# A change to a kernel

A Trainium2 kernel in raw Bass for eight cores. Each change is traced through the code before it is run; then its result is given, and at the end why.

## The reference

~~~python
import math
import jax, jax.numpy as jnp
from jax import lax
import numpy as np
D_MODEL = 1024
BATCH = 32
SEQ = 2048
DEPTH = 1
A_WIDTH = D_MODEL
A_HEADS = 8
A_HEAD_DIM = A_WIDTH // A_HEADS
CHUNK = 128
B_WIDTH = D_MODEL // 2
B_GROUP = 16
B_GROUPS = B_WIDTH // B_GROUP
STATE = 64
DT_MIN = 1e-3
DT_MAX = 1e-1
EPS = 1e-6
IN_COLS = 3 * A_WIDTH + 2 * B_WIDTH + 2 * D_MODEL
SPLITS = (A_WIDTH, 2 * A_WIDTH, 3 * A_WIDTH, 3 * A_WIDTH + B_WIDTH,
          3 * A_WIDTH + 2 * B_WIDTH, 3 * A_WIDTH + 2 * B_WIDTH + D_MODEL)
kernel_name = "hybrid_gmlp_s5_gated_block"
def rmsnorm(x, g):
    xf = x.astype(jnp.float32)
    y = xf * lax.rsqrt(jnp.mean(xf * xf, axis=-1, keepdims=True) + EPS)
    return (y * g.astype(jnp.float32)).astype(x.dtype)
def layernorm(x, g, b):
    xf = x.astype(jnp.float32)
    mu = jnp.mean(xf, axis=-1, keepdims=True)
    xc = xf - mu
    y = xc * lax.rsqrt(jnp.mean(xc * xc, axis=-1, keepdims=True) + EPS)
    return (y * g.astype(jnp.float32) + b.astype(jnp.float32)).astype(x.dtype)
def gmlp_spatial_gating(u, v, ln_g, ln_b, w_s, b_s):
    bsz, seq, _ = v.shape
    v = layernorm(v, ln_g, ln_b)
    vc = v.reshape(bsz, seq // CHUNK, CHUNK, A_HEADS, A_HEAD_DIM)
    causal = jnp.tril(jnp.ones((CHUNK, CHUNK), dtype=bool))
    w = jnp.where(causal[None], w_s, 0)
    mixed = jnp.einsum('hts,bcshd->bcthd', w, vc) + jnp.transpose(b_s)[:, :, None]
    return u * mixed.reshape(bsz, seq, A_WIDTH)
def s5_scan(xb, lam_re, lam_im, log_dt, b_re, b_im, c_re, c_im, d_skip):
    bsz, seq, _ = xb.shape
    f32 = jnp.float32
    u = xb.astype(f32).reshape(bsz, seq, B_GROUPS, B_GROUP)
    dt = jnp.exp(log_dt.astype(f32))[:, None]
    lr = lam_re.astype(f32)
    li = lam_im.astype(f32)
    mag = jnp.exp(lr * dt)
    ab_re = mag * jnp.cos(li * dt)
    ab_im = mag * jnp.sin(li * dt)
    den = lr * lr + li * li
    nr = ab_re - 1.0
    ni = ab_im
    k_re = ((nr * lr + ni * li) / den)[..., None]
    k_im = ((ni * lr - nr * li) / den)[..., None]
    br = b_re.astype(f32)
    bi = b_im.astype(f32)
    bb_re = k_re * br - k_im * bi
    bb_im = k_re * bi + k_im * br
    bu_re = jnp.einsum('gph,bsgh->bsgp', bb_re, u)
    bu_im = jnp.einsum('gph,bsgh->bsgp', bb_im, u)
    a_re = jnp.broadcast_to(ab_re[None, None], (1, seq, B_GROUPS, STATE))
    a_im = jnp.broadcast_to(ab_im[None, None], (1, seq, B_GROUPS, STATE))
    def combine(e1, e2):
        ar1, ai1, br1, bi1 = e1
        ar2, ai2, br2, bi2 = e2
        return (ar1 * ar2 - ai1 * ai2,
                ar1 * ai2 + ai1 * ar2,
                ar2 * br1 - ai2 * bi1 + br2,
                ar2 * bi1 + ai2 * br1 + bi2)
    _, _, h_re, h_im = lax.associative_scan(combine, (a_re, a_im, bu_re, bu_im), axis=1)
    y = (jnp.einsum('ghp,bsgp->bsgh', c_re.astype(f32), h_re)
         - jnp.einsum('ghp,bsgp->bsgh', c_im.astype(f32), h_im))
    y = y.reshape(bsz, seq, B_WIDTH) + d_skip.astype(f32) * xb.astype(f32)
    return y.astype(xb.dtype)
def setup_inputs(seed: int = 0) -> dict:
    key = jax.random.key(seed)
    ks = jax.random.split(key, 24)
    f32 = jnp.float32
    nrm = lambda k, shape, scale: (jax.random.normal(k, shape, f32) * scale)
    n_idx = jnp.arange(STATE, dtype=f32)
    lam_re = -0.5 + nrm(ks[7], (DEPTH, B_GROUPS, STATE), 0.01)
    lam_im = math.pi * n_idx[None, None, :] + nrm(ks[8], (DEPTH, B_GROUPS, STATE), 0.01)
    log_dt = jax.random.uniform(ks[9], (DEPTH, B_GROUPS), f32,
                                math.log(DT_MIN), math.log(DT_MAX))
    b_scale = (B_GROUP ** -0.5) / math.sqrt(2.0)
    c_scale = (STATE ** -0.5)
    return {
        "x": nrm(ks[0], (BATCH, SEQ, D_MODEL), 1.0),
        "norm_gain": 1.0 + nrm(ks[1], (DEPTH, D_MODEL), 0.01),
        "w_in": nrm(ks[2], (DEPTH, D_MODEL, IN_COLS), D_MODEL ** -0.5),
        "a_ln_gain": 1.0 + nrm(ks[3], (DEPTH, A_WIDTH), 0.01),
        "a_ln_bias": nrm(ks[4], (DEPTH, A_WIDTH), 0.01),
        "a_spatial": nrm(ks[5], (DEPTH, A_HEADS, CHUNK, CHUNK), CHUNK ** -0.5),
        "a_spatial_bias": 1.0 + nrm(ks[6], (DEPTH, A_HEADS, CHUNK), 0.1),
        "w_a_down": nrm(ks[10], (DEPTH, A_WIDTH, D_MODEL), A_WIDTH ** -0.5),
        "lambda_re": lam_re,
        "lambda_im": lam_im,
        "log_dt": log_dt,
        "b_re": nrm(ks[11], (DEPTH, B_GROUPS, STATE, B_GROUP), b_scale),
        "b_im": nrm(ks[12], (DEPTH, B_GROUPS, STATE, B_GROUP), b_scale),
        "c_re": nrm(ks[13], (DEPTH, B_GROUPS, B_GROUP, STATE), c_scale),
        "c_im": nrm(ks[14], (DEPTH, B_GROUPS, B_GROUP, STATE), c_scale),
        "d_skip": nrm(ks[15], (DEPTH, B_WIDTH), 1.0),
        "w_glu": nrm(ks[16], (DEPTH, B_WIDTH, 2 * B_WIDTH), B_WIDTH ** -0.5),
        "w_b_down": nrm(ks[17], (DEPTH, B_WIDTH, D_MODEL), B_WIDTH ** -0.5),
        "w_out": nrm(ks[18], (DEPTH, D_MODEL, D_MODEL), D_MODEL ** -0.5),
        "final_gain": 1.0 + nrm(ks[19], (D_MODEL,), 0.01),
    }
def reference(x, norm_gain, w_in, a_ln_gain, a_ln_bias, a_spatial, a_spatial_bias, w_a_down,
              lambda_re, lambda_im, log_dt, b_re, b_im, c_re, c_im, d_skip, w_glu, w_b_down,
              w_out, final_gain):
    h = x
    for l in range(DEPTH):
        xn = rmsnorm(h, norm_gain[l])
        proj = jnp.einsum('bsd,dc->bsc', xn, w_in[l])
        u_a, v_a, z_a, x_b, z_b, g_a, g_b = jnp.split(proj, SPLITS, axis=-1)
        y_a = gmlp_spatial_gating(jax.nn.gelu(u_a), jax.nn.gelu(v_a), a_ln_gain[l], a_ln_bias[l],
                                  a_spatial[l], a_spatial_bias[l])
        y_a = jnp.einsum('bsc,cd->bsd', y_a * jax.nn.silu(z_a), w_a_down[l])
        y_b = s5_scan(x_b, lambda_re[l], lambda_im[l], log_dt[l], b_re[l], b_im[l],
                      c_re[l], c_im[l], d_skip[l])
        glu_p, glu_q = jnp.split(jnp.einsum('bsc,ce->bse', jax.nn.gelu(y_b), w_glu[l]), 2, axis=-1)
        y_b = glu_p * jax.nn.sigmoid(glu_q)
        y_b = jnp.einsum('bsc,cd->bsd', y_b * jax.nn.silu(z_b), w_b_down[l])
        merged = jax.nn.sigmoid(g_a) * y_a + jax.nn.sigmoid(g_b) * y_b
        h = h + jnp.einsum('bsd,de->bse', merged, w_out[l])
    return rmsnorm(h, final_gain)
~~~

## The kernel

This version passes the check below. Parts that the changes do not touch are left out, as marked.

~~~python
import itertools
import numpy as np
from contextlib import ExitStack
import concourse.bass as bass
import concourse.mybir as mybir
from concourse.bass_utils import run_bass_kernel_spmd
F32 = mybir.dt.float32
BF16 = mybir.dt.bfloat16
AF = mybir.ActivationFunctionType
ALU = mybir.AluOpType
NCORES = 8
D = 1024
TOK = 8192
ST = 512
NST = TOK // ST
EPS = 1e-6
NR = 10
NR0 = 6
SEQ_ST = 2048 // ST
L = 4
NB = ST // L
class Buf:
    def __init__(self, name=""):
        self.name = name
        self.writers = []
        self.readers = []
        self.phase_deps = []
        self.sem = None
        self.dma_cnt = 0
class Ins:
    __slots__ = ("eng", "fn", "deps", "signal", "idx", "is_dma", "sembuf", "semval", "cnt")
    def __init__(self, eng, fn, idx, is_dma=False):
        self.eng = eng
        self.fn = fn
        self.deps = []
        self.signal = False
        self.idx = idx
        self.is_dma = is_dma
        self.sembuf = None
        self.semval = 0
        self.cnt = 0
ENGS = ("pe", "act", "dve", "pool", "sp")
class Prog:
    def __init__(self, nc):
        self.nc = nc
        self.streams = {e: [] for e in ENGS}
        self.n = 0
        self.stack = ExitStack()
        self.dmas_since_barrier = []
        self.out_stores = []
    def sbuf(self, name, shape, dtype):
        return self.stack.enter_context(self.nc.sbuf_tensor(name, list(shape), dtype))
    def psum(self, name, shape, dtype=F32):
        return self.stack.enter_context(self.nc.psum_tensor(name, list(shape), dtype))
    def _reduce(self, deps):
        best = {}
        for d in deps:
            key = ("dma", id(d.sembuf)) if d.is_dma else d.eng
            if key not in best or best[key].idx < d.idx:
                best[key] = d
        return list(best.values())
    def op(self, eng, fn, reads=(), writes=(), dma=False, sembuf=None, deps=()):
        ins = Ins(eng, fn, self.n, is_dma=dma)
        self.n += 1
        dl = list(deps)
        for b in reads:
            dl.extend(b.writers)
        for b in writes:
            if b.readers:
                b.phase_deps = self._reduce(b.readers + b.writers)
                b.readers = []
                b.writers = []
            dl.extend(b.phase_deps)
        dl = [d for d in self._reduce(dl) if d is not ins]
        for d in dl:
            d.signal = True
        ins.deps = dl
        for b in reads:
            b.readers.append(ins)
        for b in writes:
            b.writers.append(ins)
        if dma:
            sb = sembuf if sembuf is not None else (writes[0] if writes else reads[0])
            ins.sembuf = sb
            sb.dma_cnt += 1
            ins.semval = 16 * sb.dma_cnt
            self.dmas_since_barrier.append(ins)
        self.streams[eng].append(ins)
        return ins
    def barrier(self):
        last = []
        for e in ENGS:
            for ins in reversed(self.streams[e]):
                if not ins.is_dma and ins.fn is not None:
                    last.append(ins)
                    break
        deps = self._reduce(last + self.dmas_since_barrier)
        self.dmas_since_barrier = []
        for e in ENGS:
            self.op(e, None, deps=deps)
    def finalize(self):
        nc = self.nc
        st = self.stack
        engsem = {e: st.enter_context(nc.semaphore("s_" + e)) for e in ENGS}
        for e in ENGS:
            for ins in self.streams[e]:
                if ins.is_dma and ins.sembuf.sem is None:
                    ins.sembuf.sem = st.enter_context(nc.semaphore("d%d" % ins.idx))
# ... lines 109 to 117 left out
        def run(engname):
            def body(eng):
                waited = {}
                for ins in self.streams[engname]:
                    for d in ins.deps:
# ... lines 123 to 126 left out
                        k = id(sem)
                        if waited.get(k, 0) >= val:
                            continue
                        waited[k] = val
# ... lines 131 to 144 left out
    def close(self):
        self.stack.close()
BLK_U, BLK_V, BLK_ZA, BLK_XB, BLK_ZB, BLK_GA, BLK_GB = 0, 4, 8, 12, 14, 16, 20
BLK_AD, BLK_GLU, BLK_BD, BLK_WO = 24, 28, 32, 36
NBLK = 40
SEQ = ([BLK_XB, BLK_XB + 1] + list(range(BLK_V, BLK_V + 4)) + list(range(BLK_U, BLK_U + 4)) + list(range(BLK_ZA, BLK_ZA + 4))
# ... lines 151 to 154 left out
POS = {b: i for i, b in enumerate(SEQ)}
SPK_A, SPK_B, SPK_C = 214, 512, 512
SPK = SPK_A + SPK_B + SPK_C
def build_program(nst=NST):
    nc = bass.Bass("TRN2", target_bir_lowering=False)
    dt = lambda name, shape, dtype=F32, kind="ExternalInput": nc.dram_tensor(name, list(shape), dtype, kind=kind).ap()
    x_d = dt("x", [TOK, D])
    xT_d = dt("xT", [NST, 128, 8, ST])
    y_d = dt("y", [TOK, D], kind="ExternalOutput")
    wall = dt("wall", [NBLK, 128, 2048])
    spk_d = dt("spk", [128, SPK])
    a_spatial = dt("a_spatial", [128, 8, 128])
    a_sbias = dt("a_spatial_bias", [8, 128])
    final_gain = dt("final_gain", [D])
    wsc = dt("wsc", [NBLK, 128, 2048], BF16, kind="Internal")
    rsd = dt("rsd", [2, 128, 4], kind="Internal")
    P = Prog(nc)
    op = P.op
    WsT = P.sbuf("WsT", [128, 8, 128], BF16)
    TB = P.sbuf("TB", [128, 8, 128], F32)
# ... lines 175 to 177 left out
    EC = P.sbuf("EC", [128, 16, NB + 1], F32)
    ES = P.sbuf("ES", [128, 16, NB + 1], F32)
    RHO = P.sbuf("RHO", [128, 16], F32)
    WS = P.sbuf("WS", [128, 4, L, 2, 128], BF16)
    VV = P.sbuf("VV", [128, 16, L, 2, 32], BF16)
# ... lines 183 to 185 left out
    SM_N = SPK_A + 128 + 288 + 160 + 256
# ... lines 187 to 218 left out
    hsh = P.sbuf("hsh", [128, 16, 2, NB], BF16)
# ... lines 220 to 240 left out
    SCR_N = 6144
# ... lines 242 to 248 left out
    bank = lambda i: psA[:, 512 * i:512 * (i + 1)]
    rr = {"b": 0}
    def next_bank():
        i = rr["b"] % 4
        rr["b"] += 1
        return i
    b_in, b_c, b_wt, b_lg, b_bri = [Buf() for _ in range(5)]
    s5f = s5b[:].rearrange("p i c -> p (i c)")
    gzf = gusz[:].rearrange("p h t -> p (h t)").bitcast(F32)
    hsf = hsh[:].rearrange("p q r c -> p (q r c)").bitcast(F32)
    tgf = tga[:].rearrange("p h t -> p (h t)").bitcast(F32)
    LR, LI, LDT, DS = sm[:, 0:16], sm[:, 16:32], sm[:, 32:48], sm[:, 48:52]
    idf, MB, HM = sm[:, 76:204], sm[:, 204:212], sm[:, 212:214]
    ones = sm[:, SPK_A:SPK_A + 128]
    so = {"o": SPK_A + 128}
    def t16(n=16):
        o = so["o"]
        so["o"] += n
        assert so["o"] <= SM_N
        return sm[:, o:o + n]
    BR, BI, BBR, BBI = [s5f[:, 256 * i:256 * i + 256] for i in range(4)]
    U1, U2, PU1, PU2 = [s5f[:, 256 * i:256 * i + 256] for i in range(4, 8)]
    CTr, CTi = xin[0][:, 0:256], xin[0][:, 256:512]
    BmR, NBmI = xin[1][:, 0:512], xin[1][:, 512:1024]
    Wm = [[a[:, 1024 * i + 512 * r:1024 * i + 512 * r + 512] for r in range(2)] for a in (tgf, hsf) for i in range(2)]
    E1, E2 = ost
    VT1, VT2 = E1[:, 0:256], E1[:, 256:512]
    VP = [[E2[:, 512 * i + 256 * r:512 * i + 256 * r + 256] for r in range(2)] for i in range(2)]
    WT = xq[0].rearrange("p a t -> p (a t)")
    b_wblk = [Buf("wblk%d" % i) for i in range(NBLK)]
    B_a = Buf("s5a")
    def tt(eng, out, a, b, o, reads=(), w=None):
        w = B_a if w is None else w
        op(eng, lambda e: e.tensor_tensor(out=out, in0=a, in1=b, op=o), reads=[w] + list(reads), writes=[w])
    def act(out, in_, func, scale=1.0):
        op("act", lambda e: e.activation(out=out, in_=in_, func=func, scale=scale), reads=[b_in, B_a], writes=[B_a])
    def tsc(out, a, s1, s2, o0, o1):
        op("dve", lambda e: e.tensor_scalar(out=out, in0=a, scalar1=s1, scalar2=s2, op0=o0, op1=o1),
           reads=[b_in, B_a], writes=[B_a])
    DT, X1, MAG, TH, RH, SN, CS, SH, T1, T2, T3, AR, AI, NRr, DEN, RDEN, KR, KI = [t16() for _ in range(18)]
    PWR, PWI = t16(80), t16(80)
    v3 = lambda a: a.rearrange("p (q h) -> p q h", q=16)
    g3 = lambda a: a.rearrange("p (q c) -> p q c", q=16)
    pw = lambda a, n: a[:, 16 * n:16 * n + 16]
    def csquare(c, s):
        tt("dve", T1, c, c, ALU.mult)
        tt("dve", T2, s, s, ALU.mult)
        tt("dve", T3, c, s, ALU.mult)
        tt("dve", c, T1, T2, ALU.subtract)
        tsc(s, T3, 2.0, None, ALU.mult, ALU.bypass)
    def s5_small():
        op("dve", lambda e: e.memset(mhalf[:], -0.5), writes=[b_mh])
        act(DT, LDT, AF.Exp)
        tt("dve", X1, LR, DT, ALU.mult, [b_in])
        tt("dve", TH, LI, DT, ALU.mult, [b_in])
        act(MAG, X1, AF.Exp)
        act(RH, X1, AF.Exp, float(L))
        act(SN, TH, AF.Sin, 1.0 / 16.0)
        act(SH, TH, AF.Sin, 1.0 / 32.0)
        tt("dve", T1, SH, SH, ALU.mult)
        tsc(CS, T1, -2.0, 1.0, ALU.mult, ALU.add)
        for _ in range(4):
            csquare(CS, SN)
        tt("dve", AR, MAG, CS, ALU.mult)
        tt("dve", AI, MAG, SN, ALU.mult)
    B_m = Buf("bm")
    def release(bufs):
        last = [P.streams[e][-1] for e in ("dve", "act", "pool", "pe")]
        for b in bufs:
            b.readers += last
    def quanta_w():
        tsc(NRr, AR, -1.0, None, ALU.add, ALU.bypass)
        tt("dve", T1, LR, LR, ALU.mult)
        tt("dve", T2, LI, LI, ALU.mult)
        tt("dve", DEN, T1, T2, ALU.add)
        op("dve", lambda e: e.reciprocal(out=RDEN, in_=DEN), reads=[B_a], writes=[B_a])
        yield
        tt("dve", T1, NRr, LR, ALU.mult)
        tt("dve", T2, AI, LI, ALU.mult)
        tt("dve", T3, T1, T2, ALU.add)
        tt("dve", KR, T3, RDEN, ALU.mult)
        yield
        tt("dve", T1, AI, LR, ALU.mult)
        tt("dve", T2, NRr, LI, ALU.mult)
        tt("dve", T3, T1, T2, ALU.subtract)
        tt("dve", KI, T3, RDEN, ALU.mult)
        yield
        bq = lambda a, n=16: a.unsqueeze(2).to_broadcast([128, 16, n])
        tt("dve", v3(U1), v3(BR), bq(KR), ALU.mult, [b_bri])
        tt("dve", v3(U2), v3(BI), bq(KI), ALU.mult, [b_bri])
        tt("dve", v3(BBR), v3(U1), v3(U2), ALU.subtract)
        yield
        tt("dve", v3(U1), v3(BI), bq(KR), ALU.mult)
        tt("dve", v3(U2), v3(BR), bq(KI), ALU.mult)
        tt("dve", v3(BBI), v3(U1), v3(U2), ALU.add)
        yield
        op("dve", lambda e: e.memset(pw(PWR, 0), 1.0), writes=[B_a])
        op("dve", lambda e: e.memset(pw(PWI, 0), 0.0), writes=[B_a])
        op("dve", lambda e: e.tensor_copy(out=pw(PWR, 1), in_=AR), reads=[B_a], writes=[B_a])
        op("dve", lambda e: e.tensor_copy(out=pw(PWI, 1), in_=AI), reads=[B_a], writes=[B_a])
        m_ = 1
        while m_ < L:
            r3 = lambda a, lo, n: a[:, 16 * lo:16 * (lo + n)].rearrange("p (n q) -> p n q", n=n)
            br = pw(PWR, m_).unsqueeze(1).to_broadcast([128, m_, 16])
            bi = pw(PWI, m_).unsqueeze(1).to_broadcast([128, m_, 16])
            t1 = U1[:, 0:16 * m_].rearrange("p (n q) -> p n q", n=m_)
            t2 = U2[:, 0:16 * m_].rearrange("p (n q) -> p n q", n=m_)
            tt("dve", t1, r3(PWR, 1, m_), br, ALU.mult)
            tt("dve", t2, r3(PWI, 1, m_), bi, ALU.mult)
            tt("dve", r3(PWR, m_ + 1, m_), t1, t2, ALU.subtract)
            yield
            tt("dve", t1, r3(PWR, 1, m_), bi, ALU.mult)
            tt("dve", t2, r3(PWI, 1, m_), br, ALU.mult)
            tt("dve", r3(PWI, m_ + 1, m_), t1, t2, ALU.add)
            yield
            m_ *= 2
        csquare(CS, SN)
        yield
        csquare(CS, SN)
        yield
        w_calc(0)
        w_calc(1)
        w_calc(2)
        w_calc(3)
        op("dve", lambda e: e.memset(EC[:, :, 0:1], 1.0), writes=[b_ec])
        op("dve", lambda e: e.memset(ES[:, :, 0:1], 0.0), writes=[b_ec])
        op("dve", lambda e: e.tensor_copy(out=EC[:, :, 1:2], in_=CS.unsqueeze(2)), reads=[B_a], writes=[b_ec])
        op("dve", lambda e: e.tensor_copy(out=ES[:, :, 1:2], in_=SN.unsqueeze(2)), reads=[B_a], writes=[b_ec])
        yield
        E13, E23 = g3(E1), g3(E2)
        n = 1
        while n < NB:
            cb = EC[:, :, n:n + 1].to_broadcast([128, 16, n])
            sb = ES[:, :, n:n + 1].to_broadcast([128, 16, n])
            tt("dve", E13[:, :, 0:n], EC[:, :, 1:n + 1], cb, ALU.mult, w=b_ec)
            tt("dve", E23[:, :, 0:n], ES[:, :, 1:n + 1], sb, ALU.mult, w=b_ec)
            if n > 16:
                yield
            tt("dve", EC[:, :, n + 1:2 * n + 1], E13[:, :, 0:n], E23[:, :, 0:n], ALU.subtract, w=b_ec)
            if n >= 16:
                yield
            tt("dve", E13[:, :, 0:n], EC[:, :, 1:n + 1], sb, ALU.mult, w=b_ec)
            if n > 32:
                yield
            tt("dve", E23[:, :, 0:n], ES[:, :, 1:n + 1], cb, ALU.mult, w=b_ec)
            if n > 16:
                yield
            tt("dve", ES[:, :, n + 1:2 * n + 1], E13[:, :, 0:n], E23[:, :, 0:n], ALU.add, w=b_ec)
            n *= 2
            yield
        op("dve", lambda e: e.tensor_copy(out=RHO[:], in_=RH), reads=[B_a], writes=[b_ec])
        yield
        op("dve", lambda e: e.memset(BmR, 0.0), writes=[B_m])
        op("dve", lambda e: e.memset(NBmI, 0.0), writes=[B_m])
        for m in range(2):
            sl = slice(64 * m, 64 * m + 64)
            op("dve", lambda e, m=m, sl=sl: e.tensor_copy(out=g3(BmR)[sl, :, 16 * m:16 * m + 16], in_=v3(BBR)[sl]),
               reads=[B_a, B_m], writes=[B_m])
            op("dve", lambda e, m=m, sl=sl: e.tensor_scalar(out=g3(NBmI)[sl, :, 16 * m:16 * m + 16], in0=v3(BBI)[sl], scalar1=-1.0,
                                                          scalar2=None, op0=ALU.mult, op1=ALU.bypass),
               reads=[B_a, B_m], writes=[B_m])
        yield
    def quanta_v():
        b_vt = Buf("vt")
        b_vp = [Buf("vp0"), Buf("vp1")]
        for b in [b_vt] + b_vp:
            b.readers = list(b_ec.writers)
        kb = {}
        def k_evict(n):
            bk = kb[n]
            for T in range(4):
                i4 = bank(bk)[:, 64 * T:64 * T + 64].rearrange("p (s o) -> p s o", s=4).unsqueeze(2).to_broadcast([128, 4, 2, 16])
                m4 = MB.rearrange("p (s m) -> p s m", s=4).unsqueeze(3).to_broadcast([128, 4, 2, 16])
                v4 = lambda a: a.rearrange("p (s m o) -> p s m o", s=4, m=2)
                if n == 0:
                    KT = VT1[:, 0:128]
                    op("dve", lambda e, i4=i4, m4=m4, KT=KT, v4=v4: e.tensor_tensor(out=v4(KT), in0=i4, in1=m4, op=ALU.mult),
                       reads=[b_bank[bk], b_in], writes=[b_vt])
                    op("dve", lambda e, T=T, KT=KT: e.scalar_tensor_tensor(out=Kc[:, T, 0, :], in0=idf, scalar=DS[:, T:T + 1], in1=KT,
                                                                          op0=ALU.mult, op1=ALU.add), reads=[b_vt, b_in], writes=[b_kc])
                else:
                    op("dve", lambda e, T=T, n=n, i4=i4, m4=m4, v4=v4: e.tensor_tensor(out=v4(Kc[:, T, n, :]), in0=i4, in1=m4, op=ALU.mult),
                       reads=[b_bank[bk], b_in], writes=[b_kc])
        for n in range(L + 1):
            pr = pw(PWR, n).unsqueeze(2).to_broadcast([128, 16, 16])
            pi = pw(PWI, n).unsqueeze(2).to_broadcast([128, 16, 16])
            (VPr, VPi), bv = VP[n % 2], b_vp[n % 2]
            def vtt(out, a, b, o, reads, w):
                op("dve", lambda e: e.tensor_tensor(out=v3(out), in0=v3(a), in1=b, op=o), reads=reads, writes=[w])
            vtt(VT1, CTr, pr, ALU.mult, [b_c, B_a], b_vt)
            vtt(VT2, CTi, pi, ALU.mult, [b_c, B_a], b_vt)
            vtt(VPr, VT1, v3(VT2), ALU.subtract, [b_vt], bv)
            yield
            if n >= 1:
                k_evict(n - 1)
            vtt(VT1, CTr, pi, ALU.mult, [b_c, B_a], b_vt)
            vtt(VT2, CTi, pr, ALU.mult, [b_c, B_a], b_vt)
            vtt(VPi, VT1, v3(VT2), ALU.add, [b_vt], bv)
            yield
            if n >= 1:
                for m in range(2):
                    sl = slice(64 * m, 64 * m + 64)
                    for r in range(2):
                        op("act", lambda e, j=n - 1, m=m, sl=sl, r=r, src=(VPr, VPi)[r]: e.activation(
                            out=VV[sl, :, j, r, 16 * m:16 * m + 16], in_=v3(src)[sl], func=AF.Copy, scale=(1.0, -1.0)[r]),
                           reads=[bv], writes=[b_vv])
            if n < L:
                bk = kb[n] = next_bank()
                for T in range(4):
                    o, o2 = slice(128 * T, 128 * T + 128), slice(64 * T, 64 * T + 64)
                    op("pe", lambda e, o=o, o2=o2, bk=bk, VPr=VPr: e.matmul(bank(bk)[:, o2], lhsT=BmR[:, o], rhs=VPr[:, o2], start=True, stop=False,
                                                                           skip_group_check=True), reads=[B_m, bv], writes=[b_bank[bk]])
                    op("pe", lambda e, o=o, o2=o2, bk=bk, VPi=VPi: e.matmul(bank(bk)[:, o2], lhsT=NBmI[:, o], rhs=VPi[:, o2], start=False, stop=True,
                                                                           skip_group_check=True), reads=[B_m, bv], writes=[b_bank[bk]])
        release(b_ost + b_xin)
    op("pool", lambda e: e.memset(VV[:].rearrange("p q j r c -> p (q j r c)"), 0.0), writes=[b_vv])
    b_pu = Buf("pu")
    b_wm = [Buf("wm%d" % j) for j in range(4)]
    def w_calc(j):
        n = L - 1 - j
        Ws, bw = Wm[j], b_wm[j]
        pr = pw(PWR, n).unsqueeze(2).to_broadcast([128, 16, 16])
        pi = pw(PWI, n).unsqueeze(2).to_broadcast([128, 16, 16])
        def ptt(out, a, b, o, reads, w):
            op("pool", lambda e: e.tensor_tensor(out=out, in0=a, in1=b, op=o), reads=reads, writes=[w])
        for r, (p1, p2, o) in enumerate(((pr, pi, ALU.subtract), (pi, pr, ALU.add))):
            ptt(v3(PU1), v3(BBR), p1, ALU.mult, [B_a], b_pu)
            ptt(v3(PU2), v3(BBI), p2, ALU.mult, [B_a], b_pu)
            ptt(v3(PU1), v3(PU1), v3(PU2), o, [b_pu], b_pu)
            ptt(Ws[r].rearrange("p (q m h) -> p q m h", q=16, m=2), v3(PU1).unsqueeze(2).to_broadcast([128, 16, 2, 16]),
                HM.unsqueeze(1).unsqueeze(3).to_broadcast([128, 16, 2, 16]), ALU.mult, [b_pu, b_in], bw)
    def w_out(j):
        for r in range(2):
            bk = next_bank()
            for T in range(4):
                o = slice(128 * T, 128 * T + 128)
                op("pe", lambda e, r=r, o=o, bk=bk: e.transpose(bank(bk)[:, o], Wm[j][r][:, o], idf), reads=[b_wm[j], b_in],
                   writes=[b_bank[bk]])
            op("act", lambda e, r=r, bk=bk: e.activation(out=WS[:, :, j, r, :], in_=bank(bk).rearrange("p (T c) -> p T c", T=4), func=AF.Copy),
               reads=[b_bank[bk]], writes=[b_ws])
    def w_outs():
        for j in range(L):
            w_out(j)
            yield
        release(b_tga + b_hsh + b_s5t)
    def spatial_setup():
        op("pool", lambda e: e.affine_select(out=WT.rearrange("p (h t) -> p h t", h=8), in_=WT.rearrange("p (h t) -> p h t", h=8),
                                             pattern=[[0, 8], [1, 128]], compare_op=ALU.is_ge, fill=0.0, base=0, channel_multiplier=-1),
           reads=[b_wt], writes=[b_wt, b_xq[0]])
        for (o_, i_) in ((lngc, sm[:, 60:68]), (lnbc, sm[:, 68:76])):
            op("dve", lambda e, o_=o_, i_=i_: e.tensor_scalar(out=o_[:], in0=i_, scalar1=2.0, scalar2=None, op0=ALU.mult, op1=ALU.bypass),
               reads=[b_in], writes=[b_lg])
        yield
        op("act", lambda e: e.activation(out=WsT[:].rearrange("p h t -> p (h t)"), in_=WT, func=AF.Copy), reads=[b_wt, b_xq[0]], writes=[b_wst])
        for hf in range(2):
            bk = next_bank()
            op("pe", lambda e, hf=hf, bk=bk: e.matmul(bank(bk), lhsT=ones, rhs=WT[:, 512 * hf:512 * hf + 512], start=True, stop=True),
               reads=[b_wt, b_xq[0], b_on], writes=[b_bank[bk]])
            for hh in range(4):
                h = 4 * hf + hh
                op("dve", lambda e, h=h, hh=hh, bk=bk: e.tensor_scalar(out=bank(bk)[:, 128 * hh:128 * hh + 128], in0=bank(bk)[:, 128 * hh:128 * hh + 128],
                                                                      scalar1=lnbc[:, h:h + 1], scalar2=None, op0=ALU.mult, op1=ALU.bypass),
                   reads=[b_bank[bk], b_lg], writes=[b_bank[bk]])
            yield
            tbh = TB[:, 4 * hf:4 * hf + 4, :].rearrange("p h t -> p (h t)")
            op("dve", lambda e, bk=bk, tbh=tbh: e.scalar_tensor_tensor(out=tbh, in0=tbh, scalar=2.0, in1=bank(bk), op0=ALU.mult, op1=ALU.add),
               reads=[b_bank[bk], b_fg], writes=[b_tb])
            yield
    pm = {"g": None}
    def pump(n):
        for _ in range(n):
            if pm["g"] is None:
                return
            try:
                next(pm["g"])
            except StopIteration:
                pm["g"] = None
    def flush(g):
        for _ in g:
            pass
    ld = {"next": 0, "done": -1, "st": 0, "cap": 2}
    occ = {}
    stg = [ring_all[:, 6:8, :], ring_all[:, 8:10, :]]
# ... lines 532 to 536 left out
    def stage_loads():
        while ld["st"] < NBLK and ld["st"] < ld["next"] + (3 if ld["st"] < 20 else 2):
            gp = ld["st"]
            i, w = stage_of(gp), width(gp)
            op("sp", lambda e, gp=gp, i=i, w=w: e.dma_start(out=stg[i][:, 0:w], in_=wall[SEQ[gp], :, 0:w]), writes=b_stg[i], dma=True)
            ld["st"] += 1
    def load_block(gp):
        blk, slot, w = SEQ[gp % NBLK], slot_of(gp), width(gp)
        if gp >= NBLK:
            op("sp", lambda e: e.dma_start(out=ring[slot][:, 0:w], in_=wsc[blk, :, 0:w]), reads=[b_wblk[blk]], writes=[b_ring[slot]], dma=True)
            return
        i = stage_of(gp)
        op("act", lambda e: e.activation(out=ring[slot][:, 0:w], in_=stg[i][:, 0:w], func=AF.Copy), reads=b_stg[i], writes=[b_ring[slot]])
        ld["next"] += 1
        stage_loads()
        ld["next"] -= 1
        op("sp", lambda e: e.dma_start(out=wsc[blk, :, 0:w], in_=ring[slot][:, 0:w]), reads=[b_ring[slot]], writes=[b_wblk[blk]], dma=True)
    def advance(cur):
        stage_loads()
        while ld["next"] < nst * NBLK and (ld["next"] <= max(cur, ld["cap"]) if cur < NBLK - 2 else ld["next"] <= cur + NR - 1):
            gp = ld["next"]
            if occ.get(slot_of(gp), -1) > ld["done"]:
                break
            load_block(gp)
            occ[slot_of(gp)] = gp
            ld["next"] += 1
    def need(gp):
        advance(gp)
        assert ld["next"] > gp, (gp, ld)
    def done(gp):
        assert gp == ld["done"] + 1, (gp, ld)
        ld["done"] = gp
        advance(gp + 1)
    statn = {"i": 0}
    def stat_slot():
        i = statn["i"] % 8
        statn["i"] += 1
        return stat[:, 2 * i:2 * i + 1], stat[:, 2 * i + 1:2 * i + 2]
    def x_rows(ap, st, C):
        return ap[st * ST + 128 * C:st * ST + 128 * C + 128, :]
    def square_into(src, b_src, acc, b_acc):
        op("act", lambda e: e.activation(out=junk[:], in_=src, func=AF.Square, accum_out=acc), reads=[b_src], writes=b_tq + [b_acc],
           deps=b_tq[0].writers + b_tq[1].writers)
    def rsqrt_mean(out, acc, b):
        op("pool", lambda e: e.tensor_scalar(out=out, in0=acc, scalar1=1.0 / D, scalar2=EPS, op0=ALU.mult, op1=ALU.add),
           reads=[b], writes=[b])
        n = out.shape[1]
        op("pool", lambda e: e.tensor_tensor(out=out, in0=out, in1=mhalf[:].to_broadcast([128, n]), op=ALU.pow),
           reads=[b, b_mh], writes=[b])
    def x_load(st, C, stats=False):
        src = x_d[st * ST:(st + 1) * ST, :].rearrange("(p c) d -> c p d", c=4)[C] if stats else x_rows(x_d, st, C)
        op("act", lambda e: e.dma_start(out=xin[C][:], in_=src), writes=[b_xin[C]], dma=True)
    def xt_load(st, k2, eng="act"):
        s = k2
        op(eng, lambda e: e.dma_start(out=xq[s][:], in_=xT_d[st, :, 2 * k2:2 * k2 + 2, :]), writes=[b_xq[s]], dma=True)
    def stats_square(st, C):
        square_into(xin[C][:], b_xin[C], ss4[:, C:C + 1], b_ss4)
    def stats_finish(st):
        rsqrt_mean(rs4[:], ss4[:], b_ss4)
        op("pool", lambda e: e.dma_start(out=rsd[st % 2], in_=rs4[:]), reads=[b_ss4], writes=[b_rsd[st % 2]], dma=True)
    def stats_bcast(st):
        op("act", lambda e: e.dma_start(out=rs_bc[:], in_=rsd[st % 2].rearrange("p c -> (p c)").unsqueeze(0).to_broadcast([128, ST])),
           reads=[b_rsd[st % 2]], writes=[b_rsbc], dma=True)
# ... lines 600 to 627 left out
    def xn_scale(st, k):
        s = k // 2
        op("dve", lambda e: e.scalar_tensor_tensor(out=xnT[:, k, :], in0=xq[s][:, k % 2, :], scalar=gain_t[:, k:k + 1], in1=rs_bc[:],
                                                   op0=ALU.mult, op1=ALU.mult),
           reads=[b_xq[s], b_rsbc, b_in], writes=[b_xnT[k]])
    def mm8(bk, lhs, rhs, nk, bufs):
        for k in range(nk):
            op("pe", lambda e, k=k, lt=lhs(k), rt=rhs(k): e.matmul(bank(bk), lhsT=lt, rhs=rt, start=(k == 0), stop=(k == nk - 1)),
               reads=bufs(k), writes=[b_bank[bk]])
    def proj(g0, blk, ct, nk, rhs, rbufs, bk):
        gp = g0 + POS[blk + ct // 2]
        need(gp)
        slot = slot_of(gp)
        o = 128 * (ct % 2)
        mm8(bk, lambda k: ring[slot][:, 256 * k + o:256 * k + o + 128], rhs, nk, lambda k: [b_ring[slot]] + rbufs(k))
        if ct % 2 == 1:
            done(gp)
    xr = lambda k: xnT[:, k, :]
    xb_ = lambda k: [b_xnT[k]]
    def wide(gp0, lhs, sbufs, pb):
        for k in range(8):
            need(gp0 + k // 2)
            slot = slot_of(gp0 + k // 2)
            for hf in range(2):
                o = 1024 * (k % 2) + 512 * hf
                op("pe", lambda e, k=k, slot=slot, o=o, hf=hf: e.matmul(bank(pb + hf), lhsT=lhs(k),
                                                                       rhs=ring[slot][:, o:o + 512], start=(k == 0), stop=(k == 7)),
                   reads=[b_ring[slot]] + sbufs(k), writes=[b_bank[pb + hf]])
    sb = {"b": 0}
    def ws_group(Gs):
        base = sb["b"]
        for G in Gs:
            for ri in range(2):
                for j in range(L):
                    for s in range(4):
                        c0 = 256 * (G % 2) + NB * ri
                        op("pe", lambda e, G=G, s=s, ri=ri, j=j, c0=c0: e.matmul(
                            bank(base + s)[:, c0:c0 + NB], lhsT=WS[32 * s:32 * s + 32, G, j, ri, :],
                            rhs=ub[32 * s:32 * s + 32, G, NB * j:NB * j + NB],
                            start=(j == 0), stop=(j == L - 1), tile_position=(32 * s, 0), skip_group_check=True),
                           reads=[b_ub[G], b_ws], writes=[b_bank[base + s]])
    def s5_unit(G, hf):
        q0 = 4 * G + 2 * hf
        uc = 2 * G + hf
        base = sb["b"]
        src = psA[:, 512 * base:512 * base + 2048].rearrange("p (s g r c) -> p g r s c", s=4, g=2, r=2)[:, G % 2, :, 2 * hf:2 * hf + 2, :]
        sb_bufs = [b_bank[base + 2 * hf], b_bank[base + 2 * hf + 1]]
        bc4 = lambda a: a[:, q0:q0 + 2, 1:NB + 1].unsqueeze(1).to_broadcast([128, 2, 2, NB])
        sl4 = lambda i: s5t[i][:, :, :, 0:NB]
        Ta, bTa = sl4(hf), b_s5t[hf]
        Gt, bGt = sl4(2 + hf), b_s5t[2 + hf]
        Ua, Ub, bUa, bUb = sl4(4), sl4(5), b_s5t[4], b_s5t[5]
        op("dve", lambda e: e.tensor_tensor(out=Ta, in0=src, in1=bc4(EC), op=ALU.mult), reads=sb_bufs + [b_ec], writes=[bTa])
        op("dve", lambda e: e.tensor_tensor(out=src, in0=src, in1=bc4(ES), op=ALU.mult), reads=sb_bufs + [b_ec], writes=sb_bufs)
        op("dve", lambda e: e.tensor_tensor(out=src[:, 1], in0=Ta[:, 0], in1=src[:, 1], op=ALU.add), reads=sb_bufs + [bTa], writes=sb_bufs)
        op("dve", lambda e: e.tensor_tensor(out=src[:, 0], in0=Ta[:, 1], in1=src[:, 0], op=ALU.subtract), reads=sb_bufs + [bTa], writes=sb_bufs)
        for s in range(2):
            for r in range(2):
                q = q0 + s
                op("dve", lambda e, r=r, s=s, q=q: e.tensor_tensor_scan(out=Gt[:, r, s, :], data0=RHO[:, q:q + 1].to_broadcast([128, NB]),
                                                                        data1=src[:, 1 - r, s, :], initial=carry[:, r, q:q + 1],
                                                                        op0=ALU.mult, op1=ALU.add),
                   reads=sb_bufs + [b_ec, b_carry[uc]], writes=[bGt])
        op("pool", lambda e: e.tensor_tensor(out=Ua, in0=Gt, in1=bc4(EC), op=ALU.mult), reads=[bGt, b_ec], writes=[bUa])
        op("pool", lambda e: e.tensor_tensor(out=Ub, in0=Gt, in1=bc4(ES), op=ALU.mult), reads=[bGt, b_ec], writes=[bUb])
        for r, o in ((0, ALU.subtract), (1, ALU.add)):
            op("pool", lambda e, r=r, o=o: e.tensor_tensor(out=hsh[:, q0:q0 + 2, r, 1:NB], in0=Ua[:, r, :, 0:NB - 1], in1=Ub[:, 1 - r, :, 0:NB - 1], op=o),
               reads=[bUa, bUb], writes=[b_hsh[G]])
            op("pool", lambda e, r=r, o=o: e.tensor_tensor(out=carry[:, r, q0:q0 + 2].unsqueeze(2), in0=Ua[:, r, :, NB - 1:NB],
                                                           in1=Ub[:, 1 - r, :, NB - 1:NB], op=o),
               reads=[bUa, bUb], writes=[b_carry[uc]])
    def s5_first():
        op("pool", lambda e: e.tensor_copy(out=hsh[:, :, :, 0], in_=carry[:].rearrange("p r q -> p q r")), reads=b_carry, writes=b_hsh)
    def v_gelu(C):
        src = psA[:, 1024 * C:1024 * C + 1024]
        bb = [b_bank[2 * C], b_bank[2 * C + 1]]
        op("act", lambda e: e.activation(out=src, in_=src, func=AF.Gelu_apprx_tanh), reads=bb, writes=bb)
    def v_stats(C):
        bnst, mv, bmv = P_bn[C], P_mv[C], b_mv[C]
        for hf in range(2):
            op("dve", lambda e, hf=hf: e.bn_stats(out=bnst[:, hf, :], in_=bank(2 * C + hf)), reads=[b_bank[2 * C + hf]], writes=[bmv])
        op("dve", lambda e: e.bn_aggr(out=mv[:, 0:2], in_=bnst[:].rearrange("p a b -> p (a b)")), reads=[bmv], writes=[bmv])
        op("pool", lambda e: e.tensor_scalar(out=mv[:, 2:3], in0=mv[:, 1:2], scalar1=EPS, scalar2=None,
                                             op0=ALU.add, op1=ALU.bypass), reads=[bmv], writes=[bmv])
        op("pool", lambda e: e.tensor_tensor(out=mv[:, 2:3], in0=mv[:, 2:3], in1=mhalf[:], op=ALU.pow),
           reads=[bmv, b_mh], writes=[bmv])
        op("pool", lambda e: e.tensor_scalar(out=mv[:, 3:4], in0=mv[:, 0:1], scalar1=mv[:, 2:3], scalar2=-1.0,
                                             op0=ALU.mult, op1=ALU.mult), reads=[bmv], writes=[bmv])
    def v_norm(C):
        mv = P_mv[C]
        op("act", lambda e: e.activation(out=vn[:, C, :], in_=psA[:, 1024 * C:1024 * C + 1024], func=AF.Identity,
                                         scale=mv[:, 2:3], bias=mv[:, 3:4]),
           reads=[b_bank[2 * C], b_bank[2 * C + 1], b_mv[C]], writes=[b_vn[C]])
    def o_res(C):
        pb = 2 * C
        op("dve", lambda e: e.scalar_tensor_tensor(out=xin[C][:], in0=psA[:, 512 * pb:512 * pb + 1024], scalar=0.25,
                                                   in1=xin[C][:], op0=ALU.mult, op1=ALU.add),
           reads=[b_bank[pb], b_bank[pb + 1], b_xin[C]], writes=[b_xin[C]])
    ors = {}
    def o_square(C):
        ss, rs = stat_slot()
        b = Buf("rs2")
        ors[C] = (rs, b)
        square_into(xin[C][:], b_xin[C], ss, b)
        rsqrt_mean(rs, ss, b)
    b_fgl = Buf("fgl")
    def o_final(st, C):
        s = C % 2
        rs, b = ors[C]
        op("dve", lambda e: e.scalar_tensor_tensor(out=ost[s], in0=xin[C][:], scalar=rs, in1=fg_bc[:], op0=ALU.mult, op1=ALU.mult),
           reads=[b_xin[C], b, b_fgl], writes=[b_ost[s]])
        P.out_stores.append(op("pool", lambda e: e.dma_start(out=x_rows(y_d, st, C), in_=ost[s]), reads=[b_ost[s]], dma=True))
    def tile_evict(kind, ct, bk):
        if kind == "u":
            op("act", lambda e: e.activation(out=gusz[:, ct, :], in_=bank(bk), func=AF.Gelu_apprx_tanh),
               reads=[b_bank[bk]], writes=[b_gusz[ct]])
        elif kind == "za":
            s = ct % 4
            op("act", lambda e: e.activation(out=th[s][:], in_=bank(bk), func=AF.Silu), reads=[b_bank[bk]], writes=[b_th[s]])
            op("dve", lambda e: e.tensor_tensor(out=gusz[:, ct, :], in0=gusz[:, ct, :], in1=th[s][:], op=ALU.mult),
               reads=[b_th[s], b_gusz[ct]], writes=[b_gusz[ct]])
        elif kind == "xb":
            op("dve", lambda e: e.tensor_copy(out=ub[:, ct, :].rearrange("p (j b) -> p j b", j=L),
                                              in_=bank(bk).rearrange("p (b j) -> p j b", j=L)), reads=[b_bank[bk]], writes=[b_ub[ct]])
        elif kind == "zb":
            op("act", lambda e: e.activation(out=szb[:, ct, :], in_=bank(bk), func=AF.Silu), reads=[b_bank[bk]], writes=[b_szb[ct]])
        elif kind in ("ga", "gb"):
            tg, b_tg = gbt(ct) if kind == "gb" else (tga[:, ct, :], b_tga[ct])
            op("act", lambda e: e.activation(out=tg, in_=bank(bk), func=AF.Tanh, scale=0.5),
               reads=[b_bank[bk]], writes=[b_tg])
    KIND = {"u": BLK_U, "za": BLK_ZA, "xb": BLK_XB, "zb": BLK_ZB, "ga": BLK_GA, "gb": BLK_GB}
    gw, gv = quanta_w(), quanta_v()
    op("sp", lambda e: e.dma_start(out=sm[:, 0:SPK_A], in_=spk_d[:, 0:SPK_A]), writes=[b_in], dma=True)
    op("act", lambda e: e.dma_start(out=s5f[:, 0:512], in_=spk_d[:, SPK_A:SPK_A + 512]), writes=[b_bri], dma=True)
    for k2 in range(4):
        xt_load(0, k2, ("act", "sp")[k2 % 2])
    stage_loads()
    op("dve", lambda e: e.memset(ones, 1.0), writes=[b_on])
    s5_small()
    stats_first()
    pm["g"] = gw
    pump(2)
    op("act", lambda e: e.dma_start(out=xin_all[:, 0, 0:512], in_=spk_d[:, SPK_A + 512:SPK]), writes=[b_c], dma=True)
    op("act", lambda e: e.dma_start(out=TB[:].rearrange("p h t -> p (h t)"),
                                    in_=a_sbias.rearrange("h t -> (h t)").unsqueeze(0).to_broadcast([128, D])), writes=[b_fg], dma=True)
    for k in range(8):
        xn_scale(0, k)
    op("act", lambda e: e.dma_start(out=WT.rearrange("p (h t) -> p h t", h=8), in_=a_spatial), reads=[], writes=[b_wt, b_xq[0]], dma=True)
    op("act", lambda e: e.dma_start(out=fg_bc[:], in_=final_gain.unsqueeze(0).to_broadcast([128, D])), writes=[b_fgl], dma=True)
    for st in range(nst):
        g0 = st * NBLK
        nxt = st + 1 < nst
        gp = lambda blk: g0 + POS[blk]
        def xtile(kind, ct, bk):
            proj(g0, KIND[kind], ct, 8, xr, xb_, bk)
            tile_evict(kind, ct, bk)
            if st == 0:
                ld["cap"] = max(ld["cap"], ld["done"] + 3)
                pump({"xb": 3, "u": 3, "za": 2}.get(kind, 0))
        for ct in range(4):
            xtile("xb", ct, 4 + ct)
        if st > 0:
            o_final(st - 1, 2)
            o_final(st - 1, 3)
        if st == 0:
            ld["cap"] = 5
            advance(5)
        for C in range(4):
            wide(gp(BLK_V), lambda k, C=C: xnT[:, k, 128 * C:128 * C + 128], xb_, 2 * C)
            v_gelu(C)
            v_stats(C)
            if st == 0:
                ld["cap"] = min(C + 6, 7)
                advance(5)
                pump(1)
            if C > 0:
                v_norm(C - 1)
        for vb in range(4):
            done(gp(BLK_V) + vb)
        if st % SEQ_ST == 0:
            for uc in range(8):
                op("pool", lambda e, uc=uc: e.memset(carry[:, :, 2 * uc:2 * uc + 2], 0.0), writes=[b_carry[uc]])
        units = [(G, hf) for G in range(4) for hf in range(2)]
        free = (6, 7, 0, 1)
        sb["b"] = 2 if st > 0 else 0
        if st == 0:
            pm["g"] = itertools.chain(spatial_setup(), gw, w_outs(), gv)
            for ct in range(8):
                xtile("u", ct, (4, 5, 4, 5, 6, 7, 4, 5)[ct])
                if ct == 1:
                    v_norm(3)
            for ct in range(8):
                xtile("za", ct, (6, 7, 4, 5)[ct % 4])
            pump(1000)
            s5_first()
            ws_group([0, 1])
            for ct in range(8):
                xtile("ga", ct, 4 + ct % 4)
                if ct < 4:
                    s5_unit(ct // 2, ct % 2)
                if ct == 5:
                    ws_group([2, 3])
                if ct > 5:
                    s5_unit(2, ct - 6)
            for ct in range(4):
                xtile("zb", ct, 4 + ct)
                if ct < 2:
                    s5_unit(3, ct)
        else:
            s5_first()
            for ct in range(8):
                xtile("u", ct, (0, 1, 0, 1, 6, 7, 0, 1)[ct])
                if ct == 1:
                    v_norm(3)
                    ws_group([0, 1])
                    s5_unit(*units[0])
                if ct > 1 and ct % 2 == 1:
                    s5_unit(*units[ct // 2])
                if nxt and ct >= 2 and ct < 6:
                    x_load(st + 1, ct - 2, True)
            for ct in range(8):
                xtile("za", ct, free[ct % 4])
                if ct == 3:
                    ws_group([2, 3])
                if ct >= 3 and ct < 7:
                    s5_unit(*units[ct + 1])
                if ct % 2 == 1 and nxt:
                    stats_square(st + 1, ct // 2)
            if nxt:
                stats_finish(st + 1)
            for ct in range(8):
                xtile("ga", ct, free[ct % 4])
        for h in range(8):
            bk = sb["b"] + h % 4
            for C in range(4):
                op("pe", lambda e, h=h, C=C, bk=bk: e.matmul(bank(bk)[:, 128 * C:128 * C + 128],
                                                            lhsT=vn[:, C, 128 * h:128 * h + 128],
                                                            rhs=WsT[:, h, :], start=(C == 0), stop=(C == 3), skip_group_check=True),
                   reads=[b_vn[C], b_wst], writes=[b_bank[bk]])
            bj = bank(bk).rearrange("p (c t) -> p c t", c=4)
            op("dve", lambda e, h=h, bj=bj: e.scalar_tensor_tensor(
                out=bj, in0=bj, scalar=lngc[:, h:h + 1], in1=TB[:, h, :].unsqueeze(1).to_broadcast([128, 4, 128]),
                op0=ALU.mult, op1=ALU.add),
               reads=[b_bank[bk], b_tb, b_lg], writes=[b_bank[bk]])
            op("dve", lambda e, h=h, bk=bk: e.tensor_tensor(out=gusz[:, h, :], in0=bank(bk), in1=gusz[:, h, :], op=ALU.mult),
               reads=[b_bank[bk], b_gusz[h]], writes=[b_gusz[h]])
            if st > 0:
                if h < 4:
                    xtile("zb", h, free[h])
                else:
                    xtile("gb", h - 4, free[h - 4])
            elif h % 2 == 1:
                xtile("gb", h // 2, 4 + h // 2)
        if st > 0 and nxt:
            stats_bcast(st + 1)
            for k2 in range(4):
                xt_load(st + 1, k2)
        for ct in range(8):
            bk = sb["b"] + ct % 4
            proj(g0, BLK_AD, ct, 8, lambda k: gusz[:, k, :], lambda k: [b_gusz[k]], bk)
            op("dve", lambda e, ct=ct, bk=bk: e.scalar_tensor_tensor(out=yag[:, ct, :], in0=tga[:, ct, :], scalar=1.0,
                                                                    in1=bank(bk), op0=ALU.add, op1=ALU.mult),
               reads=[b_tga[ct], b_bank[bk]], writes=[b_yag[ct]])
            if st == 0:
                ld["cap"] = max(ld["cap"], ld["done"] + 3)
            if st > 0 and ct >= 4:
                x_load(st, ct - 4)
            if st == 0 and ct < 4:
                x_load(1, ct, True)
                xt_load(1, ct)
        for T in range(4):
            bk = T
            for tau in range(L):
                w = NB * (L - tau)
                op("pe", lambda e, T=T, tau=tau, w=w, bk=bk: e.matmul(
                    bank(bk)[:, NB * tau:512], lhsT=Kc[:, T, tau, :], rhs=ub[:, T, 0:w],
                    start=(tau == 0), stop=False, skip_group_check=True),
                   reads=[b_ub[T], b_kc], writes=[b_bank[bk]])
            for j in range(L):
                for ri in range(2):
                    for s in range(4):
                        q = 4 * T + s
                        op("pe", lambda e, s=s, q=q, j=j, ri=ri, bk=bk: e.matmul(
                            bank(bk)[32 * s:32 * s + 32, NB * j:NB * j + NB],
                            lhsT=VV[:, q, j, ri, :], rhs=hsh[:, q, ri, :],
                            start=False, stop=(ri == 1), tile_position=(0, 32 * s), skip_group_check=True),
                           reads=[b_hsh[T], b_vv], writes=[b_bank[bk]])
            op("act", lambda e, T=T, bk=bk: e.activation(out=gy[:, T, :].rearrange("p (b j) -> p b j", j=L),
                                                         in_=bank(bk).rearrange("p (j b) -> p b j", j=L), func=AF.Gelu_apprx_tanh),
               reads=[b_bank[bk]], writes=[b_gy[T]])
            if st == 0:
                stats_square(1, T)
                x_load(0, T)
        for ct in (4, 5):
            xtile("gb", ct, 4 + ct % 4)
        gyr = lambda k: gy[:, k, :]
        gyb = lambda k: [b_gy[k]]
        for ct in range(4):
            s = ct % 2
            gq = gp(BLK_GLU + 2 + ct // 2)
            gp_ = gp(BLK_GLU + ct // 2)
            o = 128 * (ct % 2)
            need(gq)
            need(gp_)
            b1, b2 = ct, 4 + (ct + 2) % 4
            sq_, sp_ = slot_of(gq), slot_of(gp_)
            mm8(b1, lambda k: ring[sq_][:, 256 * k + o:256 * k + o + 128], gyr, 4, lambda k: [b_ring[sq_]] + gyb(k))
            op("act", lambda e, s=s, b1=b1: e.activation(out=th[s][:], in_=bank(b1), func=AF.Tanh, scale=0.5),
               reads=[b_bank[b1]], writes=[b_th[s]])
            mm8(b2, lambda k: ring[sp_][:, 256 * k + o:256 * k + o + 128], gyr, 4, lambda k: [b_ring[sp_]] + gyb(k))
            op("dve", lambda e, s=s, b2=b2: e.scalar_tensor_tensor(out=tq[s], in0=th[s][:], scalar=1.0, in1=bank(b2),
                                                                   op0=ALU.add, op1=ALU.mult),
               reads=[b_th[s], b_bank[b2]], writes=[b_tq[s]])
            op("pool", lambda e, s=s, ct=ct: e.tensor_tensor(out=ybp[:, ct, :], in0=tq[s], in1=szb[:, ct, :], op=ALU.mult),
               reads=[b_tq[s], b_szb[ct]], writes=[b_ybp[ct]])
# ... lines 943 to 979 left out
_CACHE = {}
# ... lines 981 to 1033 left out
~~~

## The check

Each version is built for the chip and then run in the instruction-level simulator with its race detector on. The run must end, and the outputs must be finite and agree with the reference within bounds. A version can fail by a data race, a semaphore race, a deadlock, NaN or inf, wrong values, a read of memory that it has not written, or a refusal by the build. The simulator fills memory that was never written with NaN and refuses most reads of bytes that still belong to an earlier tile. The race detector takes semaphore waits and drains, with what follows from them, as order. Queue order serves between TensorE's matmuls and transposes, except in the row-tile case below; on another engine it does not order a compute instruction's write after an earlier compute instruction's read, whatever the distance. It also counts as data races, when nothing orders them, two engines on one PSUM bank and 32-partition quadrant, reads included; two matmuls from different row tiles of one tiling mode into one bank and quadrant; and two Pool instructions in which different Q7 cores both read or both write the same 16 partitions, the cores being counted from each operand's start partition. A wait on an engine's compute instruction covers its earlier compute instructions. Most reads of SBUF or PSUM bytes last written under another tensor's name are refused, padding included.

## Change 1, to the kernel above

~~~diff
--- before.py
+++ after.py
@@ -366,10 +366,6 @@
         yield
         csquare(CS, SN)
         yield
-        w_calc(0)
-        w_calc(1)
-        w_calc(2)
-        w_calc(3)
         op("dve", lambda e: e.memset(EC[:, :, 0:1], 1.0), writes=[b_ec])
         op("dve", lambda e: e.memset(ES[:, :, 0:1], 0.0), writes=[b_ec])
         op("dve", lambda e: e.tensor_copy(out=EC[:, :, 1:2], in_=CS.unsqueeze(2)), reads=[B_a], writes=[b_ec])
@@ -783,7 +779,7 @@
             tile_evict(kind, ct, bk)
             if st == 0:
                 ld["cap"] = max(ld["cap"], ld["done"] + 3)
-                pump({"xb": 3, "u": 3, "za": 2}.get(kind, 0))
+                pump({"xb": 3, "u": 2, "za": 2}.get(kind, 0))
         for ct in range(4):
             xtile("xb", ct, 4 + ct)
         if st > 0:
@@ -811,7 +807,12 @@
         free = (6, 7, 0, 1)
         sb["b"] = 2 if st > 0 else 0
         if st == 0:
-            pm["g"] = itertools.chain(spatial_setup(), gw, w_outs(), gv)
+            gs = spatial_setup()
+            next(gs)
+            s5_first()
+            for j in range(L):
+                w_calc(j)
+            pm["g"] = itertools.chain(gs, gw, gv, w_outs())
             for ct in range(8):
                 xtile("u", ct, (4, 5, 4, 5, 6, 7, 4, 5)[ct])
                 if ct == 1:
@@ -819,7 +820,6 @@
             for ct in range(8):
                 xtile("za", ct, (6, 7, 4, 5)[ct % 4])
             pump(1000)
-            s5_first()
             ws_group([0, 1])
             for ct in range(8):
                 xtile("ga", ct, 4 + ct % 4)
~~~

### Trace

1. The hunks, in order.
 - `quanta_w` loses `w_calc(0..3)`: Pool work on `PU1`/`PU2`, writing `Wm`, which overlays `tga` and `hsh`.
 - The `u` pump count goes from 3 to 2.
 - At st 0, one `next(gs)`, then `s5_first()`, then four `w_calc` calls now come before the `u` tiles. The chain becomes gs, gw, gv, w_outs.
 - The later `s5_first()` after `pump(1000)` is removed.

2. Are BBR, BBI, PWR and PWI recorded before the new `w_calc` calls? The `pump(2)`, 4 `xb` tiles at 3, and 4 V chunks at 1 give 18 steps. In `quanta_w`, BBR is written by yield 4 and BBI by yield 5. The powers end at yield 9 (m_=1, then m_=2, two yields each), and the two squarings end at 11. Everything is recorded by step 18, and each Pool read lists `B_a`, whose writers are those DVE operations. After step 11 `quanta_w` writes nothing further under `B_a`. Closed.

3. Pump counts: `u` 8×2 plus `za` 8×2 gives 32 steps, and `pump(1000)` drains the rest before `ws_group([0, 1])`. The lower count alters only placement. Closed.

4. Chain order: does `quanta_v` need `w_outs` first? Its body starts only after gw is exhausted. It reads `BmR`, `NBmI` (in `xin[1]`), `CTr` and the powers, and writes `ost` areas, `Kc` and `VV`. `w_outs` reads `Wm` through `b_wm[j]` and writes `WS`. Both take banks through `next_bank()` under `b_bank`. The areas do not meet. `release(b_ost + b_xin)` follows `quanta_v`, and `release(b_tga + b_hsh + b_s5t)` follows the transposes, both before any `ga` tile or `s5_unit`. Closed.

5. `s5_first` reads `carry`, whose eight Pool memsets to 0.0 are recorded just above it, through `b_carry`. So it writes 0 into `hsh[:, :, :, 0]`, 32 bf16 elements per partition. Its source is ready.

6. Does that zero survive? `hsf` is `hsh` bitcast to F32: 16·2·128 = 4096 bf16, which is 2048 fp32. `Wm` is built `for a in (tgf, hsf) for i in range(2)`, so Wm[2] covers hsf 0..1023 and Wm[3] covers hsf 1024..2047, each in two halves of 512. Together they cover the whole of `hsh`. `w_calc(2)` and `w_calc(3)` are recorded after `s5_first()` and write every one of those bytes. The zeros are lost.

7. Is this pair of writes a race first? Both are on Pool, over the same partitions from partition 0, so each Q7 core rewrites only its own 16. The `Ws` multiply also reads `b_pu`, whose writers are Pool instructions later than `s5_first`. Whether the wait is emitted lies in `body`, partly left out. The Trainium skill's GPSIMD page says core k handles its own partitions and starts its next share after finishing the current one, which speaks only for the chip; for the race detector the order of the two writes rests on that wait. No race is shown.

8. Does a later line rewrite column 0 before it is read? `s5_unit` writes `hsh[:, q0:q0 + 2, r, 1:NB]`, columns 1..127 only. The other Pool write goes to `carry`. The removed `s5_first()` was the only st 0 write after `w_calc`; the next call is in the `else` branch at st 1. The first consumer is the st 0 matmul with `rhs=hsh[:, q, ri, :]`, all 128 columns, column 0 included. It is ordered behind the units by `b_hsh[T]`, so it reads settled garbage.

9. What is the garbage? Element (q, r, 0) is bf16 index 128(2q+r), the low half of fp32 word 64(2q+r). In the `(q m h)` layout, a word at a multiple of 64 has m=0, h=0, so `HM` keeps one half of the partitions, presumably 64 of them, and zeroes the rest. The kept words are fp32 products with full mantissas, and their low 16 bits read as bf16 are close to random patterns. About 64·32 = 2048 such elements with a 1/256 chance of exponent 255 each gives about 8 NaN or inf, and many others are as large as 1e30 and above.

10. Spread: K is all 128 partitions, and NaN times a zero of `VV` is NaN, so bank column NB·j for each j goes NaN in the affected rows. That is tokens 0..3 of the first supertile. It passes through the gelu into `gy`, then the GLU, and on to `y`.

11. Forecast: the waits and the new order hold, so no race or hang is met first. The certain fault is column 0 of `hsh` holding reinterpreted `Wm` bits. With random mantissa halves it shows as NaN or inf; a finite but wrong result is the less likely form.

Verdict before the run: it produces NaN or inf (chance of passing: 3 in 100).

### Result

The version produced NaN or inf.

~~~text
NonfiniteError: hsh has 1 nan elements, 0.006103515625%
~~~

## Trying a fix

Steps 6 and 8 found this: 0.006103515625% is one element in 16384, the 128 × 128 operand `hsh[:, q, ri, :]`, whose column 0 holds `Wm` bits. The zeroing must follow the `w_outs` transposes and their `release`, so `s5_first()` belongs after `pump(1000)`.

~~~diff
--- before.py
+++ after.py
@@ -810,5 +810,4 @@
             gs = spatial_setup()
             next(gs)
-            s5_first()
             for j in range(L):
                 w_calc(j)
@@ -821,4 +820,5 @@
                 xtile("za", ct, (6, 7, 4, 5)[ct % 4])
             pump(1000)
+            s5_first()
             ws_group([0, 1])
             for ct in range(8):
~~~

After `pump(1000)`, `release` has put the last Pool and PE instructions among the readers of `b_hsh`, so the zeroing waits for `w_calc` and the transposes. `carry` is still 0.0 there, since the first `s5_unit` comes later. The early `w_calc` calls, the lower `u` count and the new chain order stay. A fault hidden in the overlays of `w_outs` and `quanta_v` is the remaining risk, and a small one. Chance of passing: 93 in 100.

The patched version passed the check.

The run confirms that the zeroing, put back after `pump(1000)`, leaves finite outputs within bounds. The early `w_calc` calls, the lower `u` count and the new chain order pass with it; none was tested alone, and the patched version was not run on a chip. The patch cures the fault. It gives up one part of the change, the early `s5_first()`. The printed lines show the dependencies that the zeroing records; that the waits for them are emitted rests on `body`, which is partly left out.

## Why change 1 failed

The deciding rule comes from the code: the last write to shared bytes wins, and `hsf`, hence `Wm[2]` and `Wm[3]`, shares all its bytes with `hsh`. Before the change, the zeroing came after `w_outs` and its `release`, so it was the last write to column 0. A chip would be harmed as well: the Trainium skill's GPSIMD page has each core work through its own partitions in order, so the overwrite would land there too (not run).

The trace in hindsight. The forecast was right, and steps 6 and 8 decided it. A slip in step 8: "The other Pool write goes to `carry`". `s5_unit` also has Pool write `Ua` and `Ub`; neither touches `hsh`, so the finding stands. Step 3 says that `pump(1000)` "drains the rest", but no rest is left: 4 yields of gs, 11 of gw, 10 of gv and 4 of `w_outs` make 29, fewer than the 32 steps. The order it derives stands. Step 9 expected about 2048/256 = 8 bad elements in all, or about 64/256 = 0.25 per operand; one NaN in an operand fits, though mantissa halves being close to random was a guess. Step 7 rested on the partly left-out `body` for the emitted wait; no race was reported before the NaN, and the patched version passed. The result does not show the spread to `y` of step 10, since the message names `hsh` itself.

To carry over. When an initialising write changes its place among writes to scratch that shares bytes with the same tensor, list every later write to those bytes. Where one covers initialised elements, check that they are initialised again before their first read.
